# A change to a kernel

A Trainium2 kernel in raw Bass. Each change is traced through the code before it is run; then its result is given, and at the end why.

## The inputs

From the reference program:

~~~python
D_MODEL = 1024
BATCH = 1
SEQ = 256
DEPTH = 2
GRID_W = 64
CTX_LEN = 256
N_EVEN = (DEPTH + 1) // 2
N_ODD = DEPTH // 2
EPS = 1e-6
ROPE_HEAD_DIM = 64
ROPE_FREQS = ROPE_HEAD_DIM // 4
ROPE_BASE = 10000.0
SC_WIDTH = D_MODEL // 2
DA_HEADS = 4
DA_HEAD_DIM = ROPE_HEAD_DIM
DA_V_DIM = 2 * DA_HEAD_DIM
DA_QK_WIDTH = DA_HEADS * 2 * DA_HEAD_DIM
DA_WIDTH = DA_HEADS * DA_V_DIM
Q_BLOCK = 128
EVEN_SPLITS = (SC_WIDTH, 2 * SC_WIDTH, 3 * SC_WIDTH, 3 * SC_WIDTH + DA_QK_WIDTH, 3 * SC_WIDTH + 2 * DA_QK_WIDTH)
EVEN_IN = 3 * SC_WIDTH + 2 * DA_QK_WIDTH + DA_WIDTH
EVEN_OUT = SC_WIDTH + DA_WIDTH
POOL_WINDOWS = (2, 4, 8, 16)
POOL_RADII = tuple(w // 2 for w in POOL_WINDOWS)
POOL_GROUPS = 4
POOL_WIDTH = D_MODEL // 2
POOL_GROUP_DIM = POOL_WIDTH // POOL_GROUPS
RET_HEADS = 4
RET_QK_DIM = ROPE_HEAD_DIM
RET_V_DIM = 2 * RET_QK_DIM
RET_QK_WIDTH = RET_HEADS * RET_QK_DIM
RET_WIDTH = RET_HEADS * RET_V_DIM
RET_CHUNK = 128
ODD_OUT = POOL_WIDTH + RET_WIDTH
CHUNK = 64
def setup_inputs(seed=0):
    out = dict(first_inputs(seed))
    for name, value in second_inputs(seed + 1).items():
        if name != "x":
            out[name + "_2"] = value
    return out
def setup_inputs(seed=0):
    import zlib
    import numpy as np
    out = dict(_drawn_inputs(seed))
    spreads = {}
    factors = {'da_q_norm': 8.0,
     'da_k_norm': 8.0,
     'da_lq1': 8.0,
     'da_lk1': 8.0,
     'da_lq2': 8.0,
     'da_lk2': 8.0,
     'da_subln_g': 5.304,
     'pool_scale': 5.709,
     'ret_gn_g': 8.0,
     'ffn_conv_b': 8.0,
     'gdn_norm_w_2': 8.0,
     'hgrn_lb_logits_2': 8.0,
     'hgrn_norm_w_2': 8.0,
     'gla_w_gk2_2': 3.185,
     'gla_b_gk_2': 8.0,
     'gla_norm_w_2': 22.282}
    for name, (base, spread) in spreads.items():
        noise = np.random.default_rng([zlib.crc32(name.encode()), seed]).standard_normal(out[name].shape)
        drawn = base * np.exp(spread * noise) if base else spread * noise
        out[name] = __import__('jax').numpy.asarray(drawn.astype(out[name].dtype))
    for name, factor in factors.items():
        out[name] = (out[name] * factor).astype(out[name].dtype)
    return out
~~~

## The kernel

This version passes the check below. Parts that the changes do not touch are left out, as marked.

~~~python
import math
from contextlib import ExitStack, contextmanager
import numpy as np
import concourse.bass as bass
from concourse import mybir
from concourse.alu_op_type import AluOpType as ALU
F32 = mybir.dt.float32
F32R = mybir.dt.float32r
U32 = mybir.dt.uint32
ACT = mybir.ActivationFunctionType
AX_X = mybir.AxisListType.X
P = 128
D = 1024
KC = D // P
T = 256
TC = T // P
FF = 2816
FC = FF // P
EPS = 1e-6
LN_EPS = 1e-5
LAM_INIT = 0.8 - 0.6 * math.exp(-0.3 * 0)
DN_ALPHA = 8 ** 0.25
# ... lines 23 to 28 stand in the diff
NSUB = P // SUB
FIRST_LEVEL = 4
MOD_TILES = 16
MOD_LATER = 32 + 48
SHARED = 24
EV_OUT_MODS = 5
HR = 4
HG = 8
GDN_TILES = ([("k", h) for h in range(8)] + [("z", h) for h in range(6)] + [("q", h) for h in range(4)] + [("z", 6)]
# ... lines 38 to 62 left out
class Signal:
    def __init__(self, sem, ahead=0):
        self.sem, self.ahead, self.tally = sem, ahead, {}
# ... lines 66 to 70 left out
    def inc(self, by=1):
        self._of("sent")[1] += by
        return self.sem, by
    def sent(self):
        return self.sem, self._value("sent") + self.ahead
    def due(self, who, n=1):
        self._of(who)[1] += n
        return self.sem, self._value(who) + self.ahead
    def free(self, who, n=1):
        self._of(who)[1] += n
        return self.sem, self._value(who)
    def seen(self, who, back=0):
        return self.sem, self._value(who) + self.ahead - back
# ... lines 84 to 94 left out
def build(nc, a, out, stop=None):
    with ExitStack() as ctx:
# ... lines 97 to 101 left out
        def signal(name, ahead=0):
            s = Signal(ctx.enter_context(nc.semaphore(name)), ahead)
            signals.append(s)
            return s
        raw = sb("raw", [P, SLOTS, KC, P])
        w_hi = sb("w_hi", [P, SLOTS, KC, P], F32R)
        w_lo = sb("w_lo", [P, SLOTS, KC, P], F32R)
        with nc.sbuf_tensor("Xr", [P, KC, 2 * T], F32R) as Xr:
            pass
        X = sb("X", [P, KC, 2 * T])
        M = sb("M", [P, KC, T])
        R = sb("R", [P, 8, 512])
        W = sb("W", [P, 8, 512])
# ... lines 115 to 119 left out
        with nc.sbuf_tensor("mod_product", [P, D], F32) as mod_product:
# ... lines 121 to 134 left out
        with nc.sbuf_tensor("Pj", [P, 24, 2 * T], F32) as Pj:
            pass
        Fs = sb("Fs", [P, 24, 2 * T], F32R)
        with nc.sbuf_tensor("Hn", [P, 2 * KC, 2 * T], F32) as Hn:
            pass
        Xs = sb("Xs", [P, 2 * KC, 2 * T], F32R)
        hid = Fs[:, 0:22, :].rearrange("p c t -> p (c t)").rearrange("p (a c t) -> p a c t", a=2, t=T)
# ... lines 142 to 148 left out
        mod_places = [(Hn if j < 8 else Pj)[:, 2 * (j % 8):2 * (j % 8) + 2, :].rearrange("p c t -> p (c t)") for j in range(MOD_TILES)]
        x_scaled = [Pj[:, 16 + m, :] for m in range(KC)]
        c_rows = M[:, :, :].rearrange("p c t -> p (c t)").rearrange("p (s d) -> p s d", s=2)
        gb = psum("gb", [P, BANKS, 512])
        mb = psum("mb", [P, 3, 512])
        sbank = psum("sbank", [P, 512])
        free_banks = [mb[:, 2, :], sbank[:, :]]
        score_banks = [mb[:, 0, :], mb[:, 1, :], mb[:, 2, :], sbank[:, :]]
        vec_in = signal("vec_in")
        x_in = [signal(f"x_in{g}") for g in range(4)]
        mod_first = [signal(f"mod_first{g}") for g in range(MOD_TILES // 2)]
        mod_out = signal("mod_out")
        mod_kept = signal("mod_kept")
        const_made = signal("const_made")
        consts_rest = signal("consts_rest")
        later_consts = signal("later_consts")
        c_rows_in = signal("c_rows_in")
        c_rows_ready = signal("c_rows_ready")
# ... lines 167 to 172 stand in the diff
        loaded = [signal(f"loaded{s}") for s in range(SLOTS)]
        hi_ready = signal("hi_ready")
        lo_ready = signal("lo_ready")
        gemm_out = signal("gemm_out")
        gemm_taken = signal("gemm_taken", BANKS)
        dve_step = signal("dve_step")
        act_step = signal("act_step")
        stored = signal("stored")
# ... lines 181 to 261 left out
        gate_lo = signal("gate_lo")
        spans = signal("spans")
        spans_exp = signal("spans_exp")
        level_rows = signal("level_rows")
        low_ones = signal("low_ones")
        low_rank = signal("low_rank")
        low_kept = signal("low_kept")
        low_out = signal("low_out")
        block = ctx.enter_context(nc.Block())
# ... lines 271 to 277 stand in the diff
            plan = plan[:[p[0] for p in plan].index(stop) + 1]
        runs, kinds = [], []
        for name, n, kind in plan:
            if kind == "split":
                if not kinds or kinds[-1] == "raw":
                    runs.append(0)
                runs[-1] += n
            kinds += [kind] * n
        @block.sync
        def _(sp):
            def mod_pair(g):
                to = (Hn if g < 4 else Pj)[:, 4 * (g % 4):4 * (g % 4) + 4, :].rearrange("p c t -> p (c t)").rearrange("p (a n) -> p a n", a=2)
                sp.dma_start(to, a["mod"][2 * g:2 * g + 2].rearrange("a p n -> p a n")).then_inc(*mod_first[g].inc(16))
            sp.dma_start(vec[:, :], a["vec"]).then_inc(*vec_in.inc(16))
            mod_pair(0)
            mod_pair(1)
            for g in range(2, MOD_TILES // 2):
                mod_pair(g)
                if g < 6:
                    rows = slice(2 * (g - 2), 2 * (g - 1))
                    sp.dma_start(X[:, rows, :], a["x"][:, rows, :]).then_inc(*x_in[g - 2].inc(16))
            start = 0
            for name, first, n, kind in [(name, *run, kind) for name, n, kind in plan for run in ORDER.get(name, ((0, n),))]:
                down = name.startswith("down")
                src = a[name]
                def load(chunk, part, slot, after):
                    if after is not None:
                        sp.wait_ge(after[0].sem, after[1])
                    blocks = PARTS[part] if down else KC
                    of = src[chunk] if isinstance(chunk, int) else src[bass.ds(chunk, 1)].rearrange("a p n -> p (a n)")
                    sp.dma_start(raw[:, slot, 0:blocks, :].rearrange("p k n -> p (k n)"),
                                 of[:, part * KC * P:(part * KC + blocks) * P]).then_inc(loaded[slot].sem, 16)
                def used(g):
# ... lines 311 to 316 stand in the diff
                    start += n
                    continue
                per = 12 if down else SLOTS
                peel = 0 if start >= SLOTS and kinds[start - 1] == kinds[start] else per
                for t in range(peel):
                    load(t // 3 if down else first + t, t % 3 if down else 0, t % SLOTS, used(start + t - SLOTS))
                with sp.Fori(0, (n - peel) // per) as i:
                    for u in range(per):
                        g, t = start + peel + u - SLOTS, peel + u
                        by, count = used(g)
                        load(i * 4 + t // 3 if down else i * per + (first + t), t % 3 if down else 0, u % SLOTS, (by, i * per + count))
# ... lines 328 to 333 left out
        def pool_levels(pool):
# ... lines 335 to 337 left out
            same, upper, part = (X[:, r, T + P:2 * T] for r in range(3))
# ... lines 339 to 357 left out
        def _(pool):
# ... lines 359 to 366 left out
            for i, s in enumerate(s for s in signals if s.ahead):
                nc.gpsimd.memset(credit[:, i:i + 1], 0.0).then_inc(s.sem, s.ahead)
            def load(t, u):
                pool.dma_start(mod_ring[u], (a["mod_later"][t] if isinstance(t, int) else a["mod_later"][bass.ds(t, 1)].rearrange("a p n -> p (a n)"))).then_inc(mod_loaded[u].sem, 16)
# ... lines 371 to 415 left out
        class Ahead:
            def __init__(self, n):
                self.n, self.runs, self.left, self.at = n, list(runs), 0, 0
            def begin(self):
                self.left, self.at = self.runs.pop(0), 0
            def next(self):
                slot = (self.at + self.n) % SLOTS if self.left > self.n else None
                self.at += 1
                self.left -= 1
                return slot
# ... lines 426 to 428 left out
        ahead = {"act": Ahead(SLOTS), "dve": Ahead(AHEAD)}
        def split_hi(act, slot, fresh=False):
            if slot is None:
                return
            act.wait_ge(*loaded[slot].due("act", 16))
            if not fresh:
                act.wait_ge(*gemm_out.seen("act"))
            nc.scalar.activation(w_hi[:, slot], raw[:, slot], ACT.Identity).then_inc(*hi_ready.inc())
        def split_lo(dve, slot):
            if slot is None:
# ... lines 439 to 452 stand in the diff
        def act_tile(act, tiles=1, wait=False):
            for _ in range(tiles):
                here = gemm_out.due("act")
                if wait:
                    act.wait_ge(*here)
                split_hi(act, ahead["act"].next())
        def dve_tile(dve, tiles=1):
            for _ in range(tiles):
                split_lo(dve, ahead["dve"].next())
        def dve_pass(dve, tiles):
            with repeat(dve, tiles // SLOTS, *dve_counts):
                dve_tile(dve, SLOTS)
                gemm_out.due("dve", SLOTS)
                gemm_taken.due("dve", SLOTS)
            ahead["dve"].skip(tiles - SLOTS)
        def pe_block(to, w_slot, k, x_hi, x_lo, start, stop):
            nc.tensor.matmul(to, w_hi[:, w_slot, k, :], x_hi, start=start, stop=False)
            nc.tensor.matmul(to, w_hi[:, w_slot, k, :], x_lo, start=False, stop=False)
            return nc.tensor.matmul(to, w_lo[:, w_slot, k, :], x_hi, start=False, stop=stop)
        def pe_group(pe, first, n, ready, order=tuple(range(KC))):
            for u in range(first, first + AHEAD):
                pe.wait_ge(*lo_ready.due("pe"))
                pe.wait_ge(*gemm_taken.free("pe"))
            for k in order:
                ready(k)
                for u in range(first, first + AHEAD):
                    last = pe_block(gb[:, u % BANKS, 0:n], u % SLOTS, k, Xs[:, k, 0:n], Xs[:, KC + k, 0:n], k == order[0], k == order[-1])
                    if k == order[-1]:
                        last.then_inc(*gemm_out.inc())
        def pe_features(pe, tiles, n, ready=None):
            def tile(u):
                pe.wait_ge(*lo_ready.due("pe"))
                pe.wait_ge(*gemm_taken.free("pe"))
                for k in range(KC):
                    last = pe_block(gb[:, u % BANKS, 0:n], u % SLOTS, k, Xs[:, k, 0:n], Xs[:, KC + k, 0:n], k == 0, k == KC - 1)
                last.then_inc(*gemm_out.inc())
            peel = SLOTS if ready or tiles == SLOTS else 0
            if ready:
                pe_group(pe, 0, n, ready)
            for u in range(AHEAD if ready else 0, peel):
                tile(u)
            if tiles > peel:
                with repeat(pe, (tiles - peel) // SLOTS, (gemm_out, "sent", SLOTS), (gemm_taken, "pe", SLOTS), (lo_ready, "pe", SLOTS)):
                    for u in range(SLOTS):
                        tile(u)
        def pe_tokens(pe, tiles, n):
            with repeat(pe, tiles // SLOTS, (gemm_out, "sent", SLOTS), (gemm_taken, "pe", SLOTS), (lo_ready, "pe", SLOTS)):
                for u in range(0, SLOTS, 2):
                    pe.wait_ge(*lo_ready.due("pe", 2))
                    pe.wait_ge(*gemm_taken.free("pe", 2))
                    per = n // P // 2
                    for t in range(n // P):
                        to = gb[:, u + t // per, (t % per) * T:(t % per + 1) * T].rearrange("p (a c) -> p a c", a=2)
                        cols = slice(t * P, (t + 1) * P)
# ... lines 507 to 511 left out
                    last.then_inc(*gemm_out.inc(2))
# ... lines 513 to 517 left out
        def pe_stats(pe, n, layer_norm):
            pe.wait_ge(*sums_kept.due("pe"))
            if layer_norm:
                nc.tensor.matmul(mb[:, 2, 0:T], ones[:, :], x_sum, start=True, stop=False)
            nc.tensor.matmul(sbank[:, 0:n], ones[:, :], sq_sum(n), start=True, stop=False)
            if layer_norm:
                pe.wait_ge(*gemm_taken.seen("pe"))
                nc.tensor.matmul(mb[:, 2, 0:T], ones[:, :], X[:, KC - 1, 0:T], start=False, stop=True).then_inc(*mean_done.inc())
            pe.wait_ge(*sq_ready.due("pe", KC))
            nc.tensor.matmul(sbank[:, 0:n], ones[:, :], squares_at(KC - 1, n), start=False, stop=True).then_inc(*sum_done.inc())
        def pe_warm(pe, n):
            for _ in range(n):
                nc.tensor.matmul(mb[:, 0, :], ones[:, :], vec[:, 0:512], start=True, stop=True)
        def pe_out(pe, n, ready, layer_norm=False, warm=5, order=tuple(range(KC))):
            pe_group(pe, 0, n, ready, order)
            for m in range(AHEAD, KC):
                pe.wait_ge(*lo_ready.due("pe"))
                pe.wait_ge(*gemm_taken.free("pe"))
                for k in range(KC):
                    last = pe_block(gb[:, m % BANKS, 0:n], m % SLOTS, k, Xs[:, k, 0:n], Xs[:, KC + k, 0:n], k == 0, k == KC - 1)
# ... lines 538 to 566 stand in the diff
                nc.scalar.preload_act_table_set(name)
                table["now"] = name
        LN_EXP, SILU = "natural_log_exp_and_others", "silu_and_others"
        def act_squares(act, n, tiles):
            use_table(LN_EXP)
            for m in range(KC):
                act_tile(act, tiles) if tiles > 0 else gemm_out.due("act", -tiles)
                act.wait_ge(*gemm_taken.due("act"))
                if m > 2:
                    act.wait_ge(*sq_added.due("act"))
                nc.scalar.activation(squares_at(m, n) if m else sq_sum(n), X[:, m, 0:n], ACT.Square, scale=1 / 32).then_inc(*sq_ready.inc())
            sq_added.due("act")
        def normed_tile(m, n):
            return W[:, 4 + m % 4, :] if n > T else work[:, m, :]
        def act_rms(act, layer, norm, n):
            act.wait_ge(*sum_done.due("act_sum"))
            alink(act, nc.scalar.activation(W[:, 2, 0:n], sbank[:, 0:n], ACT.Ln, bias=eps[:, 0:1]))
# ... lines 584 to 593 left out
        def dve_split(dve, src, k, n, sig):
            link(dve, nc.vector.tensor_copy(Xs[:, k, 0:n], src))
            nc.vector.tensor_tensor(Xs[:, KC + k, 0:n], src, Xs[:, k, 0:n], ALU.subtract).then_inc(*sig.inc())
        def dve_rms(dve, n):
            sum_done.due("dve_sum")
            dve.wait_ge(*rstd_ready.due("dve"))
            def norm(m):
                if m >= 4 and n > T:
                    dve.wait_ge(*h_ready.sent())
                nc.vector.tensor_tensor(normed_tile(m, n)[:, 0:n], X[:, m, 0:n], W[:, 3, 0:n], ALU.mult).then_inc(*normed.inc())
            norm(0)
            norm(1)
            for m in range(KC):
# ... lines 607 to 609 left out
                if n == T:
                    nc.vector.tensor_tensor(Xs[:, KC + m, 0:T], work[:, m, :], Xs[:, m, 0:T], ALU.subtract).then_inc(*h_ready.inc())
                else:
                    dve_split(dve, normed_tile(m, n)[:, 0:n], m, n, h_ready)
        def pe_h(pe):
            def ready(k):
                pe.wait_ge(*h_ready.due("pe"))
            return ready
# ... lines 618 to 623 left out
        def dve_ln(dve, split=True):
# ... lines 625 to 627 left out
            def centre(m):
                nc.vector.tensor_tensor(work[:, m, :], X[:, m, 0:T], W[:, 2, T:2 * T], ALU.subtract).then_inc(*centred.inc())
# ... lines 630 to 636 left out
            nc.vector.tensor_tensor(W[:, 3, 0:T], sbank[:, 0:T], W[:, 2, 0:T], ALU.subtract).then_inc(*moments.inc())
# ... lines 638 to 640 left out
            for m in range(KC):
# ... lines 642 to 646 left out
                if split:
                    nc.vector.tensor_tensor(Xs[:, KC + m, 0:T], X[:, m, 0:T], Xs[:, m, 0:T], ALU.subtract).then_inc(*h_ready.inc())
        def act_ln(act, which, i, split=True):
# ... lines 650 to 652 left out
            for m in range(KC):
                act.wait_ge(*normed.due("act"))
                gain = dict(bias=vcol(f"{which}_b", KC * i + m), scale=vcol(f"{which}_g", KC * i + m))
                if split:
                    nc.scalar.activation(Xs[:, m, 0:T], work[:, m, :], ACT.Identity, **gain)
                nc.scalar.activation(X[:, m, 0:T], work[:, m, :], ACT.Identity, **gain).then_inc(*affine.inc())
        def dve_sums(dve, m, n, layer_norm):
# ... lines 660 to 662 left out
            dve.wait_ge(*gemm_taken.seen("dve"))
            if layer_norm:
                if m > 1:
                    dve.wait_ge(*x_added.sent())
                nc.vector.tensor_tensor(x_sum, X[:, 0, 0:T] if m == 1 else x_sum, X[:, m, 0:T], ALU.add).then_inc(*x_added.inc())
            if m > 1:
                dve.wait_ge(*sq_added.sent())
            dve.wait_ge(*sq_ready.seen("dve"))
            nc.vector.tensor_tensor(sq_sum(n), sq_sum(n), squares_at(m, n), ALU.add).then_inc(*sq_added.inc())
            if m == KC - 2:
                dve.wait_ge(*sq_added.sent())
# ... lines 674 to 680 stand in the diff
                if tiles > 0:
                    dve_tile(dve, max(tiles - 1, 1))
                dve.wait_ge(*gemm_out.due("dve", abs(tiles)))
                gemm_taken.due("dve")
                if layer is None:
# ... lines 686 to 694 stand in the diff
                            last.then_inc(*dve_step.inc())
                last.then_inc(*gemm_taken.inc())
                if stats:
                    dve_sums(dve, m, stats, layer is None)
                if tiles > 1:
                    dve_tile(dve)
        def dve_ffn(dve, layer, n, split=True, mods=None):
            conv = layer is not None
            def pair(i):
                for u in range(2):
                    j = i * 2 + u
                    ab, bb = gb[:, 2 * u, 0:n], gb[:, 2 * u + 1, 0:n]
                    dve_tile(dve)
                    here = gemm_out.due("dve")
                    if conv:
                        dve.wait_ge(*here)
                        at = lambda c: vec[:, bass.ds(i * 2 + (u + c), 1)] if not isinstance(i, int) else vec[:, j + c:j + c + 1]
                        tap = [at(VC["ffn_conv"] + 66 * layer + 22 * t) for t in range(3)]
# ... lines 713 to 722 left out
                    dve.wait_ge(*gemm_out.due("dve"))
# ... lines 724 to 727 left out
                    if split:
                        link(dve, nc.vector.tensor_tensor(g, g, bb, ALU.mult))
                        link(dve, nc.vector.tensor_copy(hid[:, 0, jj, :], g))
                        nc.vector.tensor_tensor(hid[:, 1, jj, :], g, hid[:, 0, jj, :], ALU.subtract).then_inc(*gemm_taken.inc(2))
                    else:
                        nc.vector.tensor_tensor(Pj[:, jj, 0:n], g, bb, ALU.mult).then_inc(*gemm_taken.inc(2))
# ... lines 734 to 744 left out
        def act_ffn(act, layer, n, split=True):
            conv = layer is not None
            use_table(SILU)
            def pair():
                for u in range(2):
                    act_tile(act, 1, wait=not conv)
                    if conv:
                        act.wait_ge(*conv_done.due("act"))
                    src = W[:, 6 + u, 0:n] if conv else gb[:, 2 * u, 0:n]
                    nc.scalar.activation(W[:, 4 + u, 0:n], src, ACT.Silu).then_inc(*silu_done.inc())
# ... lines 755 to 762 left out
        def act_keep(act, chunks, to, src, func=ACT.Identity):
            if func == ACT.Silu:
                use_table(SILU)
            with repeat(act, chunks // BANKS, *act_counts, (gemm_taken, "sent", BANKS)) as i:
                for u in range(BANKS):
                    act_tile(act, 1, wait=True)
                    gemm_taken.due("act")
                    nc.scalar.activation(to(i * BANKS + u), src(gb[:, u, :]), func).then_inc(*gemm_taken.inc())
            ahead["act"].skip(chunks - BANKS)
        def act_keep_tokens(act, tiles, n, to):
            per = n // P // 2
            with repeat(act, tiles // BANKS, *act_counts, (gemm_taken, "sent", BANKS)) as i:
                for u in range(0, BANKS, 2):
                    act_tile(act, 2, wait=True)
                    gemm_taken.due("act", 2)
                    for b in range(2):
                        nc.scalar.activation(to(i * 2 + u // 2)[:, b * per:(b + 1) * per, :],
                                             gb[:, u + b, 0:per * T].rearrange("p (t n) -> p t n", n=T), ACT.Identity).then_inc(*gemm_taken.inc())
# ... lines 781 to 786 left out
        def gn_sums(pe, count, parts=1, banks=score_banks, start=True):
# ... lines 788 to 797 left out
        def gn_roots(act, items, out=0, parts=1, banks=score_banks, floor=eps[:, 0:1]):
# ... lines 799 to 803 left out
            def hi(i):
                src, _, gate = items[i]
                y = src if gate is None else gate
                act.wait_ge(*gn_y.due("act"))
                nc.scalar.activation(gn_rows(i, y, out), y, ACT.Identity).then_inc(*gn_hi.inc())
# ... lines 809 to 815 left out
        def gn_dve_out(dve, items, parts=1, out=0):
            n = 2 * T // parts
            def gated(i):
                dve.wait_ge(*gn_sq.due("dve"))
                src, gains, gate = items[i]
                if gate is None:
                    nc.vector.tensor_scalar(src, src, gains[0], None, ALU.mult).then_inc(*dve_step.inc())
# ... lines 823 to 827 left out
            def apply(i):
                src, gains, gate = items[i]
# ... lines 830 to 838 left out
            def lo(i):
                src, _, gate = items[i]
                y = src if gate is None else gate
                dve.wait_ge(*gn_hi.due("dve"))
                nc.vector.tensor_tensor(gn_rows(i, y, KC + out), y, gn_rows(i, y, out), ALU.subtract).then_inc(*gn_applied.inc())
# ... lines 844 to 852 left out
        def rope_pe(pe, src, i, wait):
            wait()
            pe.wait_ge(*roped.free("pe"))
            nc.tensor.matmul(free_banks[i % 2][:, 0:T], swap[:, :], src[:, 0:T], start=True, stop=True).then_inc(*turned.inc())
        def rope_dve(dve, src, i):
            dve.wait_ge(*turned.due("dve"))
            dve.wait_ge(*roped.sent())
            nc.vector.tensor_tensor(W[:, 2, 0:T], src[:, 0:T], rope_cos[:, :], ALU.mult).then_inc(*dve_step.inc())
            link(dve, nc.vector.tensor_tensor(W[:, 2, T:2 * T], free_banks[i % 2][:, 0:T], rope_sin[:, :], ALU.mult))
            nc.vector.tensor_tensor(src[:, 0:T], W[:, 2, 0:T], W[:, 2, T:2 * T], ALU.add).then_inc(*roped.inc())
# ... lines 863 to 865 left out
        def pe_first(pe):
            pe.wait_ge(*silu_c_ready.due("pe"))
            for j in range(MOD_TILES):
                if j % 2 == 0:
                    pe.wait_ge(*mod_first[j // 2].due("pe", 16))
                if j == 14:
                    sq_ready.due("pe", KC)
                    pe.wait_ge(*sq_added.due("pe", KC - 1))
                    nc.tensor.matmul(sbank[:, :], ones[:, :], sq_sum(2 * T), start=True, stop=True).then_inc(*sum_done.inc())
# ... lines 875 to 886 left out
        def act_first(act):
# ... lines 888 to 891 left out
            def keep(b):
                act.wait_ge(*mod_out.due("act"))
                nc.scalar.activation(mod_row[:, b * 512:(b + 1) * 512], gb[0:2, b, :], ACT.Identity).then_inc(*mod_kept.inc())
            def square(m):
# ... lines 896 to 899 left out
                nc.scalar.activation(first_squares(m), X[:, m, :], ACT.Square, scale=1 / 32).then_inc(*sq_ready.inc())
# ... lines 901 to 926 left out
        def dve_first(dve):
# ... lines 928 to 935 left out
            def scaled(m):
                nc.vector.tensor_tensor(x_scaled[m], X[:, m, :], W[:, 3, :], ALU.mult).then_inc(*normed.inc())
# ... lines 938 to 962 left out
        def dve_mod_tile(dve, at, u):
            dve.wait_ge(*mod_loaded[u].due("dve", 16))
            here = slice(at, at + 1) if isinstance(at, int) else bass.ds(at, 1)
            sums = small[:, 80 + 2 * u:82 + 2 * u]
            product = W[:, 2:4, :].rearrange("p c t -> p (c t)")
            for s in range(2):
                last = nc.vector.tensor_tensor_reduce(mod_ring[u] if s else product, mod_ring[u], c_rows[:, s, :], 1.0, 0.0, ALU.mult, ALU.add,
                                                      sums[:, s:s + 1])
                link(dve, last)
            b = vcol("mod_b", 0, 96)
            nc.vector.tensor_tensor(mod_all[:, here, :], sums.unsqueeze(1), b[:, here].unsqueeze(2).broadcast_to([P, 1, 2]),
                                    ALU.add).then_inc(*mod_used.inc())
# ... lines 975 to 1011 left out
        def pe_even(pe):
            pe.wait_ge(*lam_prod.due("pe"))
            nc.tensor.matmul(mb[:, 2, 0:2], ones[0:64, :], small[0:64, 0:2], start=True, stop=True).then_inc(*lam_sum.inc())
            def norm(s):
                if s < 8:
                    pe.wait_ge(*gn_sq.due("pe"))
                    nc.tensor.matmul(mb[:, s % 2, :], halves[:, :], W[:, 4 + s % 2, :], start=True, stop=True).then_inc(*gn_sum.inc())
                if 2 <= s < 10:
                    rope_pe(pe, Pj[:, s - 2], s - 2, lambda: pe.wait_ge(*gn_applied.due("pe")))
# ... lines 1021 to 1025 left out
            for n in range(4, 8):
                pe.wait_ge(*lo_ready.due("pe"))
                pe.wait_ge(*gemm_taken.free("pe"))
                half(gb[:, n % BANKS, :], n % SLOTS, range(KC)).then_inc(*gemm_out.inc())
                norm(n - 4)
            for u in (0, 2):
                pe.wait_ge(*lo_ready.due("pe", 2))
                pe.wait_ge(*gemm_taken.free("pe", 2))
                for t in range(4):
                    to = gb[:, u + t // 2, (t % 2) * T:(t % 2 + 1) * T].rearrange("p (a c) -> p a c", a=2)
                    cols = slice(t * P, (t + 1) * P)
# ... lines 1037 to 1041 left out
                    if t == 3:
                        last.then_inc(*gemm_out.inc(2))
# ... lines 1044 to 1059 left out
            def mix(u):
                h, b = UNITS[u]
                if b == 0 and h:
                    pe.wait_ge(*gn_sq.seen("pe", -h))
# ... lines 1064 to 1069 left out
            def unit(s):
# ... lines 1071 to 1074 left out
                if s == 0:
                    pe.wait_ge(*roped.seen("pe"))
                    pe.wait_ge(*gemm_taken.seen("pe", 1))
                if s < len(UNITS):
                    score(s)
                if s == 20:
                    for h in range(HR):
                        pe.wait_ge(*gn_sq.due("pe"))
                        nc.tensor.matmul(score_banks[h], ones[:, :], Pj[:, 4 + h, :], start=True, stop=True).then_inc(*gn_sum.inc())
            for n in range(12, 24):
                pe.wait_ge(*lo_ready.due("pe"))
                gemm_taken.free("pe")
                pe.wait_ge(*gemm_taken.seen("pe", 3 if n == 12 else 2))
                half(gb[:, n % 2, :], n % SLOTS, range(0, 4))
                unit(2 * (n - 12))
                half(gb[:, n % 2, :], n % SLOTS, range(4, KC)).then_inc(*gemm_out.inc())
                unit(2 * (n - 12) + 1)
            pe.wait_ge(*gemm_taken.seen("pe"))
            pe_out(pe, 2 * T, lambda k: pe.wait_ge(*mix_ready.due("pe")), warm=7, order=(4, 5, 6, 7, 0, 1, 2, 3))
        def act_even(act):
            act.wait_ge(*lam_sum.due("act"))
            nc.scalar.activation(small[:, 2:4], mb[:, 2, 0:2], ACT.Exp).then_inc(*lam_exp.inc())
# ... lines 1097 to 1100 left out
            def keep(n, bank):
                gemm_taken.due("act")
                act.wait_ge(*gemm_out.due("act"))
                nc.scalar.activation(Pj[:, n, :], gb[:, bank, :], ACT.Identity).then_inc(*gemm_taken.inc())
                split_hi(act, ahead["act"].next())
            def keep_tokens(u):
                gemm_taken.due("act", 2)
                act.wait_ge(*gemm_out.due("act", 2))
                for b in range(2):
                    nc.scalar.activation(Pj[:, 8 + 2 * b:10 + 2 * b, u * P:(u + 2) * P], gb[:, u + b, :].rearrange("p (t n) -> p t n", n=T),
                                         ACT.Identity).then_inc(*gemm_taken.inc())
                for _ in range(2):
                    split_hi(act, ahead["act"].next())
            def square(i):
                nc.scalar.activation(W[:, 4 + i % 2, :], Pj[:, i, :], ACT.Square, scale=1 / 8).then_inc(*gn_sq.inc())
# ... lines 1116 to 1151 left out
            def keep_turned(u):
                n = 2 * T if UNITS[u][1] < 2 else T
                act.wait_ge(*probs_turned.due("act"))
                nc.scalar.activation(turned_of(u)[:, 0:n], mb[:, 2, 0:n], ACT.Identity).then_inc(*probs_kept.inc())
# ... lines 1156 to 1183 left out
        def dve_even(dve):
# ... lines 1185 to 1277 left out
            def lo(i):
                dve.wait_ge(*mix_hi.due("dve"))
                k = (i + HR) % KC
                nc.vector.tensor_tensor(Xs[:, KC + k, :], mix_rows[i], Xs[:, k, :], ALU.subtract).then_inc(*mix_ready.inc())
# ... lines 1282 to 1456 left out
        def pe_gdn(pe, i, ready):
# ... lines 1458 to 1664 left out
            for g in range(4):
                if g % 2 == 0:
                    pe.wait_ge(*act_a.due("pe"))
                bank = gb[:, (2 + g) % 4, :]
# ... lines 1669 to 1677 left out
        def head_items(mixer):
            gain = {"gdn0": vcol("gdn_norm", 0), "gdn1": vcol("gdn_norm", 1), "hgrn": vcol("hgrn_norm")}[mixer]
            first = 2 if mixer in ("gdn0", "gdn1") else 0
            bank = lambda g: gb[:, (first + g) % 4, :].rearrange("p (h t) -> p h t", h=2)
            return [(bank(g), [gain], P2[:, 24 + 2 * g:26 + 2 * g, :]) for g in range(HG // 2)]
        def act_gdn(act, i):
# ... lines 1684 to 1808 left out
            for c, to, bank in ((0, v_new[0], gb), (1, state, mb), (2, v_new[1], gb)):
                for g in range(2):
                    act.wait_ge(*pe_a.due("act"))
                    nc.scalar.activation(to[:, 4 * g:4 * g + 4, :], bank[:, g, :].rearrange("p (h t) -> p h t", h=4), ACT.Identity).then_inc(*act_a.inc())
# ... lines 1813 to 1818 left out
        def dve_gdn(dve, i):
# ... lines 1820 to 1968 left out
            for l in range(FIRST_LEVEL, LEVELS):
                for g in range(4):
                    if l > FIRST_LEVEL:
                        dve.wait_ge(inv_done.sem, inv_base_dve[0] + 4 * (l - 1 - FIRST_LEVEL) + g + 1)
# ... lines 1973 to 1978 left out
                    nc.vector.copy_predicated(pair(inv_T), mask[0], mb[:, g % 2, :].rearrange("p (j t) -> p j t", j=4)).then_inc(*inv_done.inc())
# ... lines 1980 to 2027 left out
        def pe_gla_core(pe, z):
# ... lines 2029 to 2039 left out
            def own_scores(g):
                for h in range(4 * g, 4 * g + 4):
                    for t in range(TC):
                        b = 2 * (h % 4) + t
                        cols = slice(t * P, (t + 1) * P)
# ... lines 2045 to 2047 left out
            def level_scores(u):
                for l in levels_of(z.units[u][1]):
                    pe.wait_ge(*level_rows.due("pe"))
                    bank, keys, queries = score_bank(u, l), key_of(u, l), query_of(u, l)
# ... lines 2052 to 2060 left out
            pe.wait_ge(*gemm_taken.seen("pe"))
            pe.wait_ge(*gate_lo.due("pe"))
            pe.wait_ge(*level_ready.seen("pe") if z.name == "gla" else level_ready.due("pe"))
# ... lines 2064 to 2067 left out
            for u in range(len(z.units)):
                if u < 2:
                    pe.wait_ge(*mixed.due("pe") if u < z.heads // 4 else mixed.seen("pe"))
# ... lines 2071 to 2087 left out
            pe_out(pe, T, lambda k: None if k % 2 else pe.wait_ge(*gn_applied.due("pe")), layer_norm=True)
# ... lines 2089 to 2163 left out
        def act_hgrn(act):
# ... lines 2165 to 2167 left out
            for c in range(KC):
                act_tile(act, 1, wait=True)
                gemm_taken.due("act")
                nc.scalar.activation(z.k[:, c, :], gb[:, c % BANKS, 0:T], ACT.Exp, scale=-1.0).then_inc(*gemm_taken.inc())
# ... lines 2172 to 2178 left out
            for b in range(4):
                nc.scalar.activation(Xs[:, 2 * b:2 * b + 2, T:2 * T], score_banks[b].rearrange("p (a c) -> p a c", a=2), ACT.Identity).then_inc(*gate_hi.inc())
            act_keep_tokens(act, 4, T, lambda i: z.v[:, :, bass.ds((i + 2) * T, T)])
            act_gla_core(act, z)
        def dve_hgrn(dve):
# ... lines 2184 to 2201 left out
            dve.wait_ge(*gemm_taken.seen("dve"))
# ... lines 2203 to 2244 left out
        def act_gla(act):
# ... lines 2246 to 2249 left out
            nc.scalar.activation(gk_T[0:16, :], sbank[0:16, 0:T], ACT.Identity).then_inc(*low_kept.inc())
# ... lines 2251 to 2257 left out
            nc.scalar.activation(Xs[:, 0:4, T:2 * T], M[:, 0:4, :], ACT.Identity).then_inc(*gate_hi.inc())
            act_keep_tokens(act, 4, T, lambda i: z.v[:, :, bass.ds((i + 2) * T, T)])
            act_gla_core(act, z)
        def dve_gla(dve):
# ... lines 2262 to 2269 left out
            nc.vector.scalar_tensor_tensor(out=gate_log32, in0=gate_y, scalar=0.0, in1=gate_log32, op0=ALU.min, op1=ALU.subtract).then_inc(*gate_turned.inc())
            dve.wait_ge(*gate_turned.sent())
            dve.wait_ge(*gate_hi.due("dve"))
            nc.vector.tensor_tensor(Xs[:, KC:KC + 4, T:2 * T], M[:, 0:4, :], Xs[:, 0:4, T:2 * T], ALU.subtract).then_inc(*gate_lo.inc())
            dve_pass(dve, 4)
            dve_gla_core(dve, z)
        names = [p[0] for p in plan]
        second = [(i, m) for i, m in enumerate(("gdn0", "hgrn", "gla", "gdn1"))]
        @block.tensor
        def _(pe):
            pe.wait_ge(*const_made.due("pe", 4))
            pe_first(pe)
# ... lines 2282 to 2297 stand in the diff
            if "ev_in" in names:
                act_even(act)
                act_squares(act, 2 * T, 1)
                act.wait_ge(*mod_ready.due("act"))
# ... lines 2302 to 2311 stand in the diff
                act_odd(act)
                act_squares(act, T, 1)
                act_rms(act, 1, 1, T)
            if "up1" in names:
                act_ffn(act, 1, T)
                for m in range(KC):
                    act_tile(act, 3)
                    gemm_taken.due("act")
            for i, mixer in second:
                if f"{mixer}_in" in names:
                    {"hgrn": act_hgrn, "gla": act_gla}.get(mixer, lambda e: act_gdn(e, i // 3))(act)
                    act_squares(act, T, 1)
                    act_ln(act, "mix", i)
                if f"up_2_{i}" in names:
                    act_ffn(act, None, T)
                    act_squares(act, T, 3)
# ... lines 2328 to 2333 left out
        def _(dve):
# ... lines 2335 to 2337 left out
                                    ALU.mult).then_inc(*lam_prod.inc())
            dve_picks(dve)
            dve_first(dve)
            if "ev_in" in names:
                dve_even(dve)
                dve.wait_ge(*mod_summed.due("dve", 2))
                dve_residual(dve, 0, 2, 2 * T, 1, lambda m: dve_mods(dve, 1 if 1 <= m <= EV_OUT_MODS else 0), stats=2 * T)
                dve.wait_ge(*mod_summed.due("dve", SHARED // 4 - 2))
                dve_mod_done(dve, 0, (1,))
# ... lines 2347 to 2358 stand in the diff
                dve_residual(dve, 1, 2, T, 1, stats=T)
                dve_rms(dve, T)
            if "up1" in names:
                dve_ffn(dve, 1, T)
                dve_residual(dve, 1, 5, T, 3)
                dve.wait_ge(*gemm_taken.seen("dve"))
                for m in range(KC):
                    dve_split(dve, X[:, m, 0:T], m, T, h_ready)
            for i, mixer in second:
                if f"{mixer}_in" in names:
                    {"hgrn": dve_hgrn, "gla": dve_gla}.get(mixer, lambda e: dve_gdn(e, i // 3))(dve)
                    dve_residual(dve, None, 0, T, 1, stats=T)
                    dve_ln(dve)
                if f"up_2_{i}" in names:
                    dve_ffn(dve, None, T)
                    dve_residual(dve, None, 0, T, 3, stats=T)
                    dve_ln(dve, split=i < 3)
def shape_tables():
# ... lines 2377 to 2406 left out
    for g, r in enumerate((1, 2, 4, 8)):
        lo, hi = np.clip(q - r, 0, T), np.clip(q + r + 1, 0, T)
# ... lines 2409 to 2430 left out
    r["od_in"] = tile(np.concatenate([w[:, 512:1536], w[:, 0:512], w[:, 1536:2048]], 1))
# ... lines 2432 to 2479 left out
~~~

## The check

Each version is built for the chip and then run in the instruction-level simulator with its race detector on. The run must end, and the outputs must be finite and agree with the reference within bounds. A version can fail by a data race, a semaphore race, a deadlock, NaN or inf, wrong values, a read of memory that it has not written, or a refusal by the build. The simulator fills memory that was never written with NaN and refuses most reads of bytes that still belong to an earlier tile.

## Change 1, to the kernel above

~~~diff
--- before.py
+++ after.py
@@ -23,6 +23,8 @@
 SLOTS = 4
 AHEAD = SLOTS - 1
 PARTS = (8, 8, 6)
+WIDE = 16
+HI_RING = 10
 BANKS = 4
 LEVELS = 7
 SUB = 16
@@ -167,6 +169,8 @@
         mod_loaded = [signal(f"mod_loaded{s}") for s in range(4)]
         mod_used = signal("mod_used")
         mod_weighted = signal("mod_weighted")
+        hidden_ready = signal("hidden_ready")
+        hidden_hi_ready = signal("hidden_hi_ready")
         mod_summed = signal("mod_summed")
         mix_hi = signal("mix_hi")
         conv_made = signal("conv_made")
@@ -271,7 +275,7 @@
         def vcol(name, i=0, n=1):
             return vec[:, VC[name] + i:VC[name] + i + n]
         plan = [("ev_in", 24, "split"), ("ev_out", 8, "split"), ("up0", 44, "split"),
-                ("down0", 24, "raw"), ("od_in", 16, "split"), ("od_out", 8, "split"), ("up1", 44, "split"), ("down1", 24, "split")]
+                ("down0", WIDE + KC, "split"), ("od_in", 16, "split"), ("od_out", 8, "split"), ("up1", 44, "split"), ("down1", 24, "split")]
         for i, (mixer, n) in enumerate((("gdn0", 32), ("hgrn", 32), ("gla", 24), ("gdn1", 32))):
             plan += [(f"{mixer}_in", n, "split"), (f"{mixer}_out", 8, "split"), (f"up_2_{i}", 44, "split"), (f"down_2_{i}", 24, "split")]
         if stop:
@@ -311,6 +315,18 @@
                     if g < 0:
                         return None
                     return (gemm_out, g + 1) if kinds[g] == "raw" else (lo_ready, kinds[:g + 1].count("split"))
+                if name == "down0":
+                    for t in range(n):
+                        by, count = used(start + t - SLOTS)
+                        sp.wait_ge(by.sem, count)
+                        if t < WIDE:
+                            to, of = raw[:, t % SLOTS], src[:, :, t * P:(t + 1) * P].rearrange("m p n -> p m n")
+                        else:
+                            to = raw[:, t % SLOTS, 0:FC - WIDE, :].rearrange("p k n -> p (k n)")
+                            of = src[t - WIDE, :, WIDE * P:FC * P]
+                        sp.dma_start(to, of).then_inc(loaded[t % SLOTS].sem, 16)
+                    start += n
+                    continue
                 if name in ("ev_in", "gdn0_in", "gdn1_in"):
                     for t in range(n):
                         load(even_chunk(t) if name == "ev_in" else gdn_chunk(t), 0, t % SLOTS, used(start + t - SLOTS))
@@ -439,14 +455,6 @@
                 return
             dve.wait_ge(*hi_ready.due("dve"))
             nc.vector.tensor_tensor(w_lo[:, slot], raw[:, slot], w_hi[:, slot], ALU.subtract).then_inc(*lo_ready.inc())
-        def act_begin(act):
-            ahead["act"].begin()
-            for slot in range(SLOTS):
-                split_hi(act, slot)
-        def dve_begin(dve):
-            ahead["dve"].begin()
-            for slot in range(AHEAD):
-                split_lo(dve, slot)
         act_counts = ((hi_ready, "sent", BANKS), *((loaded[s], "act", 16) for s in range(SLOTS)), (gemm_out, "act", BANKS),
                       (gemm_taken, "act", BANKS))
         dve_counts = ((lo_ready, "sent", BANKS), (hi_ready, "dve", BANKS), (gemm_out, "dve", BANKS), (gemm_taken, "dve", BANKS))
@@ -538,29 +546,71 @@
                 last.then_inc(*gemm_out.inc())
             pe_stats(pe, n, layer_norm)
             pe_warm(pe, warm)
-        def pe_ffn(pe, n, split, stats, layer_norm=False, warm=5):
+        def pe_ffn(pe, n, stats, layer_norm=False, warm=5):
             pe_features(pe, 2 * FC, n, pe_h(pe))
-            if not split:
-                for s in range(SLOTS):
-                    loaded[s].due("pe", 16 * runs[0] // SLOTS)
             for m in range(KC):
                 pe.wait_ge(*gemm_taken.free("pe"))
                 for part, blocks in enumerate(PARTS):
                     slot = (3 * m + part) % SLOTS
-                    pe.wait_ge(*(lo_ready.due("pe") if split else loaded[slot].due("pe", 16)))
+                    pe.wait_ge(*lo_ready.due("pe"))
                     for b in range(blocks):
                         k = KC * part + b
                         if m == 0:
                             pe.wait_ge(*gemm_taken.seen("pe", 2 * FC + 1 - 2 * (k + 1)))
-                        to = gb[:, m % BANKS, 0:n]
-                        if split:
-                            last = pe_block(to, slot, b, hid[:, 0, k, :], hid[:, 1, k, :], k == 0, k == FC - 1)
-                        else:
-                            last = nc.tensor.matmul(to, raw[:, slot, b, :], Pj[:, k, 0:n], start=k == 0, stop=k == FC - 1)
+                        last = pe_block(gb[:, m % BANKS, 0:n], slot, b, hid[:, 0, k, :], hid[:, 1, k, :], k == 0, k == FC - 1)
                     last.then_inc(*gemm_out.inc())
             if stats:
                 pe_stats(pe, stats, layer_norm)
                 pe_warm(pe, warm)
+        down_banks = [mb[:, 0, :], mb[:, 1, :], mb[:, 2, :], sbank[:, :]] + [gb[:, u, :] for u in range(BANKS)]
+        def hidden_hi(k):
+            return Xs[:, k % HI_RING if k < WIDE else HI_RING + k - WIDE, :]
+        def pe_ffn0(pe):
+            pe_features(pe, 2 * FC, 2 * T, pe_h(pe))
+            for k in range(WIDE):
+                pe.wait_ge(*lo_ready.due("pe"))
+                pe.wait_ge(*hidden_ready.due("pe"))
+                for m in range(KC):
+                    if k == 0 and m in (4, 6):
+                        pe.wait_ge(*gemm_taken.seen("pe", 6 - m))
+                    last = pe_block(down_banks[m], k % SLOTS, m, hidden_hi(k), Fs[:, k, :], k == 0, False)
+                last.then_inc(*gemm_out.inc())
+            pe.wait_ge(*hidden_ready.due("pe", FC - WIDE))
+            for m in range(KC):
+                pe.wait_ge(*lo_ready.due("pe"))
+                for k in range(WIDE, FC):
+                    last = pe_block(down_banks[m], m % SLOTS, k - WIDE, hidden_hi(k), Fs[:, k, :], False, k == FC - 1)
+                last.then_inc(*gemm_out.inc())
+            gemm_taken.free("pe", KC)
+            pe_stats(pe, 2 * T, False)
+            pe_warm(pe, 8)
+        def act_down0(act):
+            def hi(k):
+                act.wait_ge(*gemm_taken.seen("act", 0 if k == FC - 1 else 2))
+                nc.scalar.activation(hidden_hi(k), Pj[:, k, :], ACT.Identity).then_inc(*hidden_hi_ready.inc())
+            act.wait_ge(*gemm_out.seen("act"))
+            for k in range(3):
+                hi(k)
+            for k in range(WIDE):
+                act_tile(act, 1, wait=True)
+                if k + 3 < WIDE:
+                    hi(k + 3)
+                if WIDE - FC + WIDE <= k:
+                    hi(FC - WIDE + k)
+        def dve_down0(dve):
+            def lo(k):
+                dve.wait_ge(*hidden_hi_ready.due("dve"))
+                nc.vector.tensor_tensor(Fs[:, k, :], Pj[:, k, :], hidden_hi(k), ALU.subtract).then_inc(*hidden_ready.inc())
+            for k in range(3):
+                lo(k)
+            for k in range(WIDE):
+                dve_tile(dve)
+                if k + 3 < WIDE:
+                    lo(k + 3)
+                if WIDE - FC + WIDE <= k:
+                    lo(FC - WIDE + k)
+                dve_mod_tile(dve, MOD_LATER + MOD_TILES - WIDE + k, k % 4)
+            gemm_out.due("dve", WIDE)
         table = {"now": None}
         def use_table(name):
             if table["now"] != name:
@@ -674,7 +724,7 @@
                 if layer_norm:
                     dve.wait_ge(*x_added.sent())
                 nc.vector.memset(small[:, 156:157], 0.0).then_inc(*sums_kept.inc())
-        def dve_residual(dve, layer, part, n, tiles, beside=None, stats=0):
+        def dve_residual(dve, layer, part, n, tiles, beside=None, stats=0, banks=None):
             for m in range(KC):
                 if beside:
                     beside(m)
@@ -686,9 +736,10 @@
                     last = nc.vector.scalar_tensor_tensor(out=X[:, m, 0:T], in0=X[:, m, 0:T], scalar=DN_ALPHA,
                                                           in1=gb[:, m % BANKS, 0:T], op0=ALU.mult, op1=ALU.add)
                 else:
+                    bank = banks[m] if banks else gb[:, m % BANKS, :]
                     for s in range(n // T):
                         cols = slice(s * T, (s + 1) * T)
-                        last = nc.vector.scalar_tensor_tensor(out=X[:, m, cols], in0=gb[:, m % BANKS, cols],
+                        last = nc.vector.scalar_tensor_tensor(out=X[:, m, cols], in0=bank[:, cols],
                                                               scalar=modv[:, layer, part * KC + m, s:s + 1],
                                                               in1=X[:, m, cols], op0=ALU.mult, op1=ALU.add)
                         if s + 1 < n // T:
@@ -2282,16 +2333,16 @@
             if "ev_in" in names:
                 pe_even(pe)
             if "up0" in names:
-                pe_ffn(pe, 2 * T, False, 2 * T, warm=12)
+                pe_ffn0(pe)
             if "od_in" in names:
                 pe_odd(pe)
             if "up1" in names:
-                pe_ffn(pe, T, True, 0)
+                pe_ffn(pe, T, 0)
             for i, mixer in second:
                 if f"{mixer}_in" in names:
                     {"hgrn": pe_hgrn, "gla": pe_gla}.get(mixer, lambda e, r: pe_gdn(e, i // 3, r))(pe, pe_h(pe))
                 if f"up_2_{i}" in names:
-                    pe_ffn(pe, T, True, T, layer_norm=True, warm=5 if i < 3 else 0)
+                    pe_ffn(pe, T, T, layer_norm=True, warm=5 if i < 3 else 0)
         @block.scalar
         def _(act):
             act_first(act)
@@ -2302,10 +2353,8 @@
                 act_rms(act, 0, 1, 2 * T)
             if "up0" in names:
                 act_ffn(act, 0, 2 * T, split=False)
-                for s in range(SLOTS):
-                    loaded[s].due("act", 16 * 24 // SLOTS)
-                act_squares(act, 2 * T, -3)
-                act_begin(act)
+                act_down0(act)
+                act_squares(act, 2 * T, 1)
                 act.wait_ge(*mod_ready.due("act"))
                 act_rms(act, 1, 0, 2 * T)
             if "od_in" in names:
@@ -2347,12 +2396,9 @@
                 dve_rms(dve, 2 * T)
             if "up0" in names:
                 dve_ffn(dve, 0, 2 * T, split=False, mods=SHARED)
-                def beside(m):
-                    for t in range(64 + 2 * m, 66 + 2 * m):
-                        dve_mod_tile(dve, MOD_TILES + t, t % 4)
-                dve_residual(dve, 0, 5, 2 * T, -3, beside, stats=2 * T)
+                dve_down0(dve)
+                dve_residual(dve, 0, 5, 2 * T, 1, stats=2 * T, banks=down_banks)
                 dve_mod_done(dve, 1, (0, 1))
-                dve_begin(dve)
                 dve_rms(dve, 2 * T)
             if "od_in" in names:
                 dve_odd(dve)
~~~

### Trace

1. Hunks in order.
- Constants `WIDE = 16`, `HI_RING = 10`.
- Two new semaphores, `hidden_ready` and `hidden_hi_ready`.
- The plan makes `down0` 24 split tiles instead of raw.
- SP gets its own `down0` load loop into `raw`.
- `act_begin` and `dve_begin` go.
- `pe_ffn` loses its raw path. `pe_ffn0`, `act_down0`, `dve_down0`, `down_banks` and `hidden_hi` arrive, touching `Xs`, `Fs`/`Pj`, `gb`, `mb`, `sbank`.
- `dve_residual` takes `banks`.
- The PE, ACT and DVE drivers call the new functions.

2. Do the loads fit? `down0` starts at tile 24+8+44 = 76, slot 0. For t=0, `used(72)` gives `lo_ready` >= 73, the split of the tile that last held slot 0. For t<16, `raw[:, slot]` is [128, 8, 128] and the source is `src[:, :, t*P:(t+1)*P]` turned to p m n, the same shape. For t=23 the destination is 6*128 = 768 wide, and the source is `src[7, :, 2048:2816]`, also 768. Blocks 6 and 7 of `raw` then hold an earlier tile's weights, which were written; `split_hi` copies them and PE never multiplies by them, since `k - WIDE` stops at 5. The following `od_in` has `kinds[99] == kinds[100]`, so peel is 0 and its counts continue from `used(96)`. This closes.

3. Do the runs and removed blocks agree? All kinds are now "split", so `runs` has one entry and `left` keeps counting through `down0`. The removed `loaded[s].due` skips (ACT and PE) went with the raw path; ACT now counts those loads in `split_hi`. Whether the hidden start code uses `act_begin` is in lines left out; both printed calls are removed.

4. Weight pipeline. ACT is 4 tiles ahead: at up tile 43 it splits down tile 3. DVE is 3 ahead: at up tile 43 it finishes the low part of down tile 2. In `dve_down0`, iteration k splits tile k+3, needing the high part ACT made at its iteration k-1. ACT's iteration k-1 waits for PE tile k-1, which needs low weights from DVE iteration k-4. No cycle appears. `act_tile` counts 16 outputs, then `act_squares(..., 1)` counts 8; DVE counts `gemm_out.due("dve", WIDE)` plus 8. Both come to 24, matching PE's 16+8 increments.

5. PSUM. Each of the eight `down_banks` is a separate full bank, starting at k=0 and stopping at k=21, so no group clears another's bits; the Trainium skill's PSUM page says `first_mm` clears the whole bank, and each bank here has one group. For m=4 at k=0, PE waits `gemm_taken.seen("pe", 2)`: all but the last product's two banks are taken, which frees `gb` 0 and 1. At m=6 the back is 0, which frees 2 and 3. In `dve_residual` the read of bank m follows `gemm_out` for tile 16+m. Could `pe_stats` overwrite `sbank` before residual m=3 has read it? It first waits `sums_kept`, incremented at m=6 after `dve.wait_ge(*gemm_taken.seen("dve"))`; closed. `pe_warm` on `mb[:, 0]` comes later still. `gemm_taken.free("pe", KC)` makes the next `gb[0]` write wait for residual m=4, the right bank.

6. Xs reuse. ACT waits `gemm_out.seen("act")` before `hi(0)`, so all 44 up matmuls have stopped reading `Xs`. `hi(10)` runs at ACT iteration 7, after PE tile 7, and overwrites row 0, read by PE tile 0 and by `lo(0)`, on which tile 0 waited. `hi(16..21)` use rows 10 to 15, not in the ring. `hi(k)` reads `Pj[:, k]` after all but the last product; k=21 waits for all. `lo(k)` writes `Fs[:, k]` over `Pj[:, k]`, its own input at the same addresses, after ACT's read via `hidden_hi_ready`. These close.

7. Mod tiles. `MOD_LATER + MOD_TILES - WIDE + k` = 80+k, giving 80..95; the old loop gave `MOD_TILES + 64` = 80 to 95, with the same ring slot modulo 4. Closed.

8. Does the count on `hidden_ready` name the right row? PE tile k waits `hidden_ready.due("pe")`, i.e. base+k+1, then reads `hidden_hi(k)` and `Fs[:, k, :]`. DVE increments it in the order of `lo` calls: 0,1,2 first; iterations 0 to 9 give 3..12. The second condition is `WIDE - FC + WIDE <= k`, 16-22+16 = 10. So:
- iteration 10: `lo(13)` is count 14, `lo(16)` is count 15;
- iteration 11: `lo(14)` is count 16, `lo(17)` is count 17;
- iteration 12: `lo(15)` is count 18, `lo(18)` is count 19;
- iterations 13 to 15: `lo(19)`, `lo(20)`, `lo(21)`, counts 20 to 22.

PE tile 13 waits 14, correct. PE tile 14 waits 15, which `lo(16)` meets in iteration 10, while `lo(14)` brings 16. PE tile 15 waits 16, met by `lo(14)`, while `lo(15)` is 18.

9. Does another wait of tile 14 cover it? `lo_ready` for weight tile 14 is incremented by `dve_tile` at iteration 11, the line before `lo(k + 3)` = `lo(14)`. It therefore precedes the write. `gemm_taken` is waited on only at k=0. The earlier PE tiles 12 and 13 need only counts 13 and 14. On the ACT side, `hi(14)` is issued in iteration 11, after the weight split of tile 14 (iteration 10) and after `hi(16)`, so neither `lo_ready` nor count 15 implies it. Nothing orders PE's reads of `Xs[:, 4, :]` and `Fs[:, 14, :]` after ACT's and DVE's writes of them. Tile 15 is the same for `lo(15)` on `Fs[:, 15, :]`: its weight split comes at iteration 12 just before it.

10. Could timing hide it? ACT issues `hi(14)` after tile 11, and PE has two tiles of 24 matmuls to run before tile 14, so the values may well come out right. The Trainium skill's overview says the engines run in parallel and synchronize only through semaphores, so elapsed time is no order. The final wait, `hidden_ready.due("pe", FC - WIDE)`, reaches 22 and covers all rows, but only after tiles 14 and 15 were issued.

11. Weighing: all increments of `hidden_ready` come from one queue in one sequence, so the wait itself is not ambiguous; it simply stands for the wrong row. No deadlock, shape or bank fault was found. The unordered accesses at down tile 14, then 15, are independent of schedule for a detector that goes by ordering. The forecast is a data race between the PE reads of hidden row 14 and the DVE/ACT writes of it; wrong values would follow only if PE actually overtook them.

Verdict before the run: it fails with a data race (chance of passing: 6 in 100).

### Result

The version failed with a data race.

~~~text
RaceCondition: Single-core race (core 0)
READ(Xs) without proper synchronization with prior op WRITE(Xs) which is Activation instruction #335, but this READ is only synchronized with Activation instructions through #333.
Prior Instruction I-14724 : ACT Activation wait:S[gemm_taken]>=78 out=[dt.float32r@Xs_set+2048:[[8192, 128], [1, 512]]] in=[dt.float32@Pj_set+7168:[[12288, 128], [1, 512]], 0, 1, 0] func=ActivationFunctionType.Identity  update:S[hidden_hi_ready]++1
Current Instruction I-3903 :  PE Matmult wait:S[hidden_ready]>=15 out=[dt.float32@mb_set:[[1536, 128], [1, 512]]] in=[dt.float32r@Xs_set+2048:[[8192, 128], [1, 512]], dt.float32r@w_hi_set+2048:[[4096, 128], [1, 128]]] start_tensor_calc=False stop_tensor_calc=False tile_size=(128, 128) tile_position=(0, 0) 
~~~

## Trying a fix

Steps 8 and 9 found this. The PE matmult waits `hidden_ready` >= 15, which `lo(16)` meets. The ACT write at `Pj_set+7168`, row 14, is #335, after `hi(16)`; PE is ordered only through #333. The repair makes both engines produce rows in ascending order, so PE's plain counts hold.

~~~diff
--- before.py
+++ after.py
@@ -594,8 +594,7 @@
             for k in range(WIDE):
                 act_tile(act, 1, wait=True)
-                if k + 3 < WIDE:
-                    hi(k + 3)
-                if WIDE - FC + WIDE <= k:
-                    hi(FC - WIDE + k)
+                hi(k + 3)
+            for k in range(WIDE + 3, FC):
+                hi(k)
         def dve_down0(dve):
             def lo(k):
@@ -606,9 +605,8 @@
             for k in range(WIDE):
                 dve_tile(dve)
-                if k + 3 < WIDE:
-                    lo(k + 3)
-                if WIDE - FC + WIDE <= k:
-                    lo(FC - WIDE + k)
+                lo(k + 3)
                 dve_mod_tile(dve, MOD_LATER + MOD_TILES - WIDE + k, k % 4)
+            for k in range(WIDE + 3, FC):
+                lo(k)
             gemm_out.due("dve", WIDE)
         table = {"now": None}
~~~

Rows 0 to 18 are made by the end of the loops and 19 to 21 after them, so count k + 1 on either signal stands for row k. The total stays 22, and the last PE wait follows tile 15, so ACT can finish its loop and supply it. Ring rows are still reused only after their tile. The remaining risk is a second fault in left-out lines, such as aliases or counts that the first race hid. Chance of passing: 84 in 100.

The patched version passed the check.

The run confirms that ascending production closes the race and that this check finds no second fault; the patched version was not run on a chip. In the message `Pj_set+7168`, row 14, is what the ACT instruction reads; its write is at `Xs_set+2048`, ring row 4. It cures the fault: count k + 1 now stands for row k on both signals. It gives up an overlap: on ACT rows 18 to 21 are made only once PE tile 15 is done, where change 1 had only row 21 that late, and on DVE rows 19 to 21 are made behind the last `dve_mod_tile`. The two hunks were not tested apart.

## Why change 1 failed

A wait for count k + 1 covers row k only if that row's increment is among the producer's first k + 1, or is ordered before one of them. In change 1 `lo(14)` was the sixteenth increment and `lo(15)` the eighteenth. This follows from the code: `hidden_ready.due("pe")` carries a number, and the row is chosen by PE's own index. `lo` waits by count on `hidden_hi_ready` too, so both loops need the same order.

Before the change PE read `Pj[:, k, 0:n]` directly at m == 0, behind `gemm_taken.seen("pe", 2 * FC + 1 - 2 * (k + 1))`. That count follows the products, which were made in row order. On a chip the unordered read could return stale rows; that was not run.

The trace in hindsight. The forecast was right. Steps 8 and 9 decided it, and both hold. Step 3 left open whether the hidden start code uses `act_begin`; the patched version, which also lacks it, builds and passes, which settles that for this check. The second place named, tile 15 waiting 16, was not reached by the failing run; in the patched version `lo(15)` is the sixteenth increment, so the same edit closes it. Whether PE would overtake the writes on a chip, as step 10 asks, was not run.

To carry over. When a consumer waits on a counting semaphore and picks a row by its own loop index, list the producer's increments in issue order, including any second group interleaved into the same loop, and check that each row's increment comes no later than the count its read waits for, unless another wait orders the row. An exact match of n-th increment and n-th row is one way to get this; a row that is made early, as rows 16 and 17 were, does no harm to its own read.
